# Sync-queue schedule of the attention and recurrent stages: prologue loads, output stores moved to the sync engine, and per-step engine order

A Trainium2 kernel in raw Bass, reviewed for correctness before it was run.

## The reference

~~~python
import jax, jax.numpy as jnp
from jax import lax
import numpy as np
D_MODEL = 1024
BATCH = 1
SEQ = 2048
DEPTH = 2
CHUNK = 64
N_MIXERS = 2
N_ATTN_LAYERS = (DEPTH + 1) // 2
N_RNN_LAYERS = DEPTH // 2
ATTN_HEADS = 16
ATTN_HEAD_DIM = D_MODEL // ATTN_HEADS
ATTN_WIDTH = ATTN_HEADS * ATTN_HEAD_DIM
Q_BLOCK = 128
RNN_WIDTH = D_MODEL
RNN_BLOCK_WIDTH = 256
RNN_BLOCKS = RNN_WIDTH // RNN_BLOCK_WIDTH
CONV_WIDTH = 4
LRU_C = 8.0
DEEPNORM_ALPHA = (2.0 * DEPTH) ** 0.25
DEEPNORM_BETA = (8.0 * DEPTH) ** -0.25
LN_EPS = 1e-5
kernel_name = "fox_rglru_deepnorm_hybrid"
def layer_norm(x, g, b):
    xf = x.astype(jnp.float32)
    mu = jnp.mean(xf, axis=-1, keepdims=True)
    var = jnp.mean(jnp.square(xf - mu), axis=-1, keepdims=True)
    y = (xf - mu) * lax.rsqrt(var + LN_EPS) * g.astype(jnp.float32) + b.astype(jnp.float32)
    return y.astype(x.dtype)
def forgetting_attention(x, w_in, b_f, w_out):
    B, S, _ = x.shape
    H, Dh = ATTN_HEADS, ATTN_HEAD_DIM
    proj = jnp.einsum("bsd,de->bse", x, w_in)
    q, k, v, gate = jnp.split(proj[..., :4 * ATTN_WIDTH], 4, axis=-1)
    f_logit = proj[..., 4 * ATTN_WIDTH:].astype(jnp.float32) + b_f.astype(jnp.float32)
    cum = jnp.cumsum(jax.nn.log_sigmoid(f_logit), axis=1).transpose(0, 2, 1)
    def heads(t):
        return t.reshape(B, S, H, Dh).transpose(0, 2, 1, 3)
    q = heads(q) * (Dh ** -0.5)
    k = heads(k)
    v = heads(v)
    outs = []
    for blk in range(S // Q_BLOCK):
        q0 = blk * Q_BLOCK
        q1 = q0 + Q_BLOCK
        s = jnp.einsum("bhqd,bhkd->bhqk", q[:, :, q0:q1], k[:, :, :q1]).astype(jnp.float32)
        s = s + cum[:, :, q0:q1, None] - cum[:, :, None, :q1]
        causal = (q0 + jnp.arange(Q_BLOCK))[:, None] >= jnp.arange(q1)[None, :]
        p = jax.nn.softmax(jnp.where(causal, s, -jnp.inf), axis=-1)
        outs.append(jnp.einsum("bhqk,bhkd->bhqd", p.astype(v.dtype), v[:, :, :q1]))
    o = jnp.concatenate(outs, axis=2).transpose(0, 2, 1, 3).reshape(B, S, ATTN_WIDTH)
    return jnp.einsum("bse,ed->bsd", o * jax.nn.silu(gate), w_out)
def rglru_block(x, w_in, conv_w, conv_b, w_a, b_a, w_i, b_i, lam, w_out):
    B, S, _ = x.shape
    proj = jnp.einsum("bsd,de->bse", x, w_in)
    u, gate = jnp.split(proj, 2, axis=-1)
    u_pad = jnp.pad(u, ((0, 0), (CONV_WIDTH - 1, 0), (0, 0)))
    u = conv_b + sum(u_pad[:, tap:tap + S] * conv_w[tap] for tap in range(CONV_WIDTH))
    ub = u.reshape(B, S, RNN_BLOCKS, RNN_BLOCK_WIDTH)
    r = jax.nn.sigmoid(jnp.einsum("bsnc,ncd->bsnd", ub, w_a).reshape(B, S, RNN_WIDTH) + b_a)
    i = jax.nn.sigmoid(jnp.einsum("bsnc,ncd->bsnd", ub, w_i).reshape(B, S, RNN_WIDTH) + b_i)
    log_a = -LRU_C * r.astype(jnp.float32) * jax.nn.softplus(-lam.astype(jnp.float32))
    a = jnp.exp(log_a)
    bterm = jnp.sqrt(-jnp.expm1(2.0 * log_a)) * (i * u).astype(jnp.float32)
    def combine(left, right):
        a1, b1 = left
        a2, b2 = right
        return a1 * a2, a2 * b1 + b2
    _, h = lax.associative_scan(combine, (a, bterm), axis=1)
    y = h.astype(x.dtype) * jax.nn.silu(gate)
    return jnp.einsum("bse,ed->bsd", y, w_out)
def setup_inputs(seed: int = 0) -> dict:
    key = jax.random.key(seed)
    ks = jax.random.split(key, 16)
    nA, nR = N_ATTN_LAYERS, N_RNN_LAYERS
    f32 = jnp.float32
    x = jax.random.normal(ks[0], (BATCH, SEQ, D_MODEL), f32)
    ln_g = 1.0 + 0.02 * jax.random.normal(ks[1], (DEPTH, D_MODEL), f32)
    ln_b = 0.02 * jax.random.normal(ks[2], (DEPTH, D_MODEL), f32)
    attn_w_in = jax.random.normal(ks[3], (nA, D_MODEL, 4 * ATTN_WIDTH + ATTN_HEADS), f32) * D_MODEL ** -0.5
    attn_b_f = jax.random.uniform(ks[4], (nA, ATTN_HEADS), f32, 1.0, 4.0)
    attn_w_out = jax.random.normal(ks[5], (nA, ATTN_WIDTH, D_MODEL), f32) * (ATTN_WIDTH ** -0.5 * DEEPNORM_BETA)
    rnn_w_in = jax.random.normal(ks[6], (nR, D_MODEL, 2 * RNN_WIDTH), f32) * D_MODEL ** -0.5
    rnn_conv_w = jax.random.normal(ks[7], (nR, CONV_WIDTH, RNN_WIDTH), f32) * CONV_WIDTH ** -0.5
    rnn_conv_b = 0.02 * jax.random.normal(ks[8], (nR, RNN_WIDTH), f32)
    rnn_w_a = jax.random.normal(ks[9], (nR, RNN_BLOCKS, RNN_BLOCK_WIDTH, RNN_BLOCK_WIDTH), f32) * RNN_BLOCK_WIDTH ** -0.5
    rnn_b_a = 0.02 * jax.random.normal(ks[10], (nR, RNN_WIDTH), f32)
    rnn_w_i = jax.random.normal(ks[11], (nR, RNN_BLOCKS, RNN_BLOCK_WIDTH, RNN_BLOCK_WIDTH), f32) * RNN_BLOCK_WIDTH ** -0.5
    rnn_b_i = 0.02 * jax.random.normal(ks[12], (nR, RNN_WIDTH), f32)
    a0 = jax.random.uniform(ks[13], (nR, RNN_WIDTH), f32, 0.9, 0.999)
    rnn_lambda = jnp.log(a0) - jnp.log1p(-a0)
    rnn_w_out = jax.random.normal(ks[14], (nR, RNN_WIDTH, D_MODEL), f32) * (RNN_WIDTH ** -0.5 * DEEPNORM_BETA)
    return {
        "x": x, "ln_g": ln_g, "ln_b": ln_b,
        "attn_w_in": attn_w_in, "attn_b_f": attn_b_f, "attn_w_out": attn_w_out,
        "rnn_w_in": rnn_w_in, "rnn_conv_w": rnn_conv_w, "rnn_conv_b": rnn_conv_b,
        "rnn_w_a": rnn_w_a, "rnn_b_a": rnn_b_a, "rnn_w_i": rnn_w_i, "rnn_b_i": rnn_b_i,
        "rnn_lambda": rnn_lambda, "rnn_w_out": rnn_w_out,
    }
def reference(x, ln_g, ln_b, attn_w_in, attn_b_f, attn_w_out, rnn_w_in, rnn_conv_w,
              rnn_conv_b, rnn_w_a, rnn_b_a, rnn_w_i, rnn_b_i, rnn_lambda, rnn_w_out):
    for layer in range(DEPTH):
        idx = layer // N_MIXERS
        if layer % N_MIXERS == 0:
            h = forgetting_attention(x, attn_w_in[idx], attn_b_f[idx], attn_w_out[idx])
        else:
            h = rglru_block(x, rnn_w_in[idx], rnn_conv_w[idx], rnn_conv_b[idx],
                            rnn_w_a[idx], rnn_b_a[idx], rnn_w_i[idx], rnn_b_i[idx],
                            rnn_lambda[idx], rnn_w_out[idx])
        x = layer_norm(DEEPNORM_ALPHA * x + h, ln_g[layer], ln_b[layer])
    return x
_drawn_inputs = setup_inputs
def setup_inputs(seed=0):
    import zlib
    import numpy as np
    out = dict(_drawn_inputs(seed))
    spreads = {}
    factors = {'rnn_conv_b': 5.87, 'rnn_b_a': 64.0, 'rnn_b_i': 55.859}
    for name, (base, spread) in spreads.items():
        noise = np.random.default_rng([zlib.crc32(name.encode()), seed]).standard_normal(out[name].shape)
        drawn = base * np.exp(spread * noise) if base else spread * noise
        out[name] = __import__('jax').numpy.asarray(drawn.astype(out[name].dtype))
    for name, factor in factors.items():
        out[name] = (out[name] * factor).astype(out[name].dtype)
    return out
~~~

## The kernel before

This version passed the check below.

Parts that the change does not touch are left out, as marked.

~~~python
from contextlib import ExitStack
import concourse.bass as bass
from concourse import mybir
P = 128
BANK = 512
ALU = mybir.AluOpType
ACT = mybir.ActivationFunctionType
F32 = mybir.dt.float32
F32R = mybir.dt.float32r
BF16 = mybir.dt.bfloat16
AX_X = mybir.AxisListType.X
HEADS = 16
HEAD_DIM = 64
CONV_WIDTH = 4
LRU_C = 8.0
LN_EPS = 1e-5
ALPHA = (2.0 * 2) ** 0.25
STRIP = 256
MASKED = 1e30
class Alloc:
    def __init__(self, nc, ctx, stage):
        self.nc, self.ctx, self.stage = nc, ctx, stage
    def sb(self, name, shape, dt=F32):
        return self.ctx.enter_context(self.nc.sbuf_tensor(f"{self.stage}_{name}", shape, dt))
    def ps(self, name, shape, dt=F32):
        return self.ctx.enter_context(self.nc.psum_tensor(f"{self.stage}_{name}", shape, dt))
    def sem(self, name):
        return self.nc.alloc_semaphore(f"{self.stage}_{name}")
def raw(ap):
    return ap.bitcast(F32)
def project(nc, stage, x, w, groups, gate_bias=None, cum=None):
    S, D = x.shape
    KC = D // P
    ST = S // P
    NS = S // BANK
    TILES = 8
    RING = 4
    w_v = w.rearrange("(c p) f -> p c f", p=P)
    with ExitStack() as ctx:
# ... lines 40 to 80 left out
        def _(sp):
            def load_x(i, u):
                sp.dma_start(xin[u], x[bass.ds((i * RING + u) * P, P), :]).then_inc(x_loaded[u], 16)
            def load_strip(u):
                sp.dma_start(wst[:, u, :, :], w_v[:, :, groups[0][1] + u * STRIP:groups[0][1] + (u + 1) * STRIP])\
# ... lines 86 to 99 left out
            for g, (kind, col, n, dst) in enumerate(groups):
                nxt = groups[g + 1][1] if g + 1 < len(groups) else None
                assert n % 2 == 0 and n >= 4
                def strip(j, u, load_col):
                    js = first_strip[g] + j
                    if load_col is not None:
                        sp.wait_ge(w_split, js + 1)
                        sp.dma_start(wst[:, u, :, :], w_v[:, :, bass.ds(load_col, STRIP)]).then_inc(w_loaded[u], 16)
                    for q in range(TILES):
                        s = q % RING
# ... lines 110 to 113 left out
                        if kind == "split":
                            sp.dma_start(dst[:, bass.ds(j * STRIP + m * P, P), c * BANK:(c + 1) * BANK]
                                         .rearrange("t p s -> p t s"), raw(stg[:, s, :, :])).then_inc(stored[s], 16)
                        elif kind == "rows":
                            hs = STRIP // HEAD_DIM
                            out = dst[q * 2 * P:(q + 1) * 2 * P, bass.ds(j * hs, hs), :]
                            sp.dma_start(out.rearrange("(t p) h e -> p t (h e)", t=2),
                                         raw(stg[:, s, :, :])).then_inc(stored[s], 16)
                        else:
                            sp.dma_start(dst[bass.ds(j * STRIP + m * P, P), c * BANK:(c + 1) * BANK],
                                         raw(stg[:, s, 0, :])).then_inc(stored[s], 16)
                with sp.Fori(0, n // 2 - 1) as i:
                    for u in range(2):
# ... lines 127 to 131 left out
            for s in range(RING):
                sp.wait_ge(stored[s], 16 * total_strips * TILES // RING + 16)
        @block.gpsimd
        def _(pool):
# ... lines 136 to 206 left out
        def _(act):
# ... lines 208 to 230 left out
            for g, (kind, col, n, dst) in enumerate(groups):
                func = ACT.Silu if kind == "silu" else ACT.Copy
                scale = -HEAD_DIM ** -0.5 if kind == "split" and g == 0 else 1.0
                with act.Fori(0, n // 2) as i:
                    for q in range(2 * TILES):
                        t, s = (first_strip[g] + 2 * i) * TILES + q, q % RING
                        act.wait_ge(products, t + 1 + 2 * TILES)
                        uses = (first_strip[g] + 2 * i) * (TILES // RING) + q // RING
                        act.wait_ge(stored[s], 16 * uses + 16)
                        out = raw(stg[:, s, 0, :]) if kind in ("plain", "silu") else halves(kind, s)[0]
                        nc.scalar.activation(out, source(kind, s), func, scale=scale).then_inc(evac_h, 1)
        @block.vector
        def _(dve):
# ... lines 244 to 265 left out
            if cum is not None:
                nc.vector.memset(fo, 0.0).then_inc(f_dve, 1)
                for n in range(NS):
# ... lines 269 to 271 left out
                    if n:
                        nc.vector.tensor_copy(last[:, 0:1], fcum[:, BANK - 1:BANK]).then_inc(f_dve, 1)
                    else:
                        nc.vector.memset(last[:, 0:1], 0.0).then_inc(f_dve, 1)
                    dve.wait_ge(f_dve, 6 * n + 3)
                    nc.vector.tensor_tensor_scan(fcum, fe, fo, last[:, 0:1], ALU.add, ALU.add).then_inc(f_scan, 1)
                    dve.wait_ge(f_scan, n + 1)
                    nc.vector.tensor_copy(f_out[n][0].bitcast(F32R), fcum).then_inc(f_dve, 1)
# ... lines 280 to 315 left out
def attend(nc, stage, qs, ks, vs, gs, cum, ys):
    S = qs.shape[2]
    D = qs.shape[1]
    QT = S // P
    GT = QT // 2
    GW = 2 * P
    STEPS = 2 * QT
    GROUPS = 2 * GT
    PAIRS = D // HEAD_DIM // 2
    PB = BANK // P
    n_chunks = [(s % QT) // PB + 1 for s in range(STEPS)]
    first = [sum(n_chunks[:s]) for s in range(STEPS)]
    CH = sum(n_chunks)
    ROWS = 4
    TURN_LAG = 2
    SB, TB = 2, 4
# ... lines 332 to 336 left out
    with ExitStack() as ctx:
# ... lines 338 to 361 left out
        ops = [a.ps(f"ops{i}", [P, 2, GW]) for i in range(2)]
        waited = a.sem("waited")
        const_ready = a.sem("const_ready")
        ones_ready = a.sem("ones_ready")
# ... lines 366 to 385 left out
        def _(sp):
            def head_rows(h):
                return slice(h * HEAD_DIM, (h + 1) * HEAD_DIM) if isinstance(h, int) else bass.ds(h * HEAD_DIM, HEAD_DIM)
            def load_head(it, hp):
                h = 2 * it + hp
                rows = head_rows(h)
                one = bass.ds(h, 1) if not isinstance(h, int) else slice(h, h + 1)
                wait(sp, scored, chunks_before(it, QT * (hp + 1)) - CH if hp == 0 else it * CH)
                wait(sp, weighed, it * GROUPS - GT if hp == 0 else it * GROUPS)
                sp.sem_inc(waited, 1)
                lo, hi = slice(0, HEAD_DIM), slice(HEAD_DIM, P)
                A = HEAD_DIM
# ... lines 398 to 405 left out
                sp.dma_start(raw(val[hp][:, :, :]), vs[:, one, :].rearrange("(t p) h e -> p t (h e)", p=P))\
                    .then_inc(val_loaded[hp], 16)
            def load_gate(it, g):
                h = 2 * it + g // GT
                rows = head_rows(h)
                wait(sp, scaled, it * GROUPS + g - 3)
                sp.sem_inc(waited, 1)
                c = g % GT * GW
                sp.dma_start(gate[:, g % 4, :], gs[rows, c:c + GW]).then_inc(gate_loaded[g % 4], 16)
            def pair(it, last):
                for g in range(GROUPS):
                    if not (last and g + 2 >= GROUPS):
                        load_gate(it, g + 2)
                    h = 2 * it + g // GT
                    rows = head_rows(h)
                    wait(sp, y_ready, it * GROUPS + g + 1)
                    sp.sem_inc(waited, 1)
                    c = g % GT * GW
                    sp.dma_start(ys[0, rows, c:c + GW], raw(yh[:, g % 2, :])).then_inc(y_stored[g % 2], 16)
                    sp.dma_start(ys[1, rows, c:c + GW], raw(yl[:, g % 2, :])).then_inc(y_stored[g % 2], 16)
                    if g == 0:
                        load_head(it, 1)
                    if g == GT and not last:
                        load_head(it + 1, 0)
            load_head(0, 0)
            load_gate(0, 0)
            load_gate(0, 1)
            pair(0, False)
            with sp.Fori(1, PAIRS - 1) as it:
                pair(it, False)
            pair(PAIRS - 1, True)
            for i in range(2):
                sp.wait_ge(y_stored[i], 16 * GROUPS * PAIRS)
        @block.gpsimd
        def _(pool):
            for t in (ident, identb, mask):
                nc.gpsimd.memset(t[:, :], 0.0).then_inc(const_ready, 1)
            pool.wait_ge(const_ready, 3)
            for t in (ident, identb):
                nc.gpsimd.affine_select(out=t[:, :], in_=t[:, :], compare_op=ALU.not_equal, fill=1.0, base=0,
                                        pattern=[[-1, P]], channel_multiplier=1).then_inc(const_ready, 1)
            nc.gpsimd.affine_select(out=mask[:, :], in_=mask[:, :], compare_op=ALU.is_ge, fill=MASKED, base=0,
                                    pattern=[[-1, P]], channel_multiplier=1).then_inc(const_ready, 1)
            def pair(it):
                for g in range(GROUPS):
                    n = it * GROUPS + g
                    b = g % 2
                    wait(pool, gate_loaded[g % 4], 16 * (it * (GROUPS // 4) + g // 4 + 1))
                    wait(pool, summed, n + 1)
                    nc.gpsimd.tensor_tensor(scale[:, b, :], scale[:, b, :], gate[:, g % 4, :], ALU.mult)\
                        .then_inc(scaled, 1)
                    wait(pool, y_stored[b], 32 * (it * (GROUPS // 2) + g // 2))
                    wait(pool, scaled, n + 1)
                    wait(pool, y_ready, n)
                    nc.gpsimd.tensor_tensor(yh[:, b, :], att[:, b, :], scale[:, b, :], ALU.mult).then_inc(gated, 1)
# ... lines 461 to 463 left out
            pair(0)
            with pool.Fori(1, PAIRS) as it:
                pair(it)
        @block.tensor
        def _(pe):
            pe.wait_ge(const_ready, 6)
            def score(it, s, j):
# ... lines 471 to 479 left out
                K = HEAD_DIM + 4
# ... lines 481 to 495 left out
            def weigh(it, g, lo, hi):
                hp, gh, b = g // GT, g % GT, g % 2
                KT = 2 * gh + 2
# ... lines 499 to 515 left out
            def step(it, s, begun):
# ... lines 517 to 521 left out
                KT = 2 * (w_g % GT) + 2
# ... lines 523 to 545 left out
        def _(act):
# ... lines 547 to 562 left out
            def move(it, g):
# ... lines 564 to 567 left out
                nc.scalar.activation(scale[:, b, :], ops[b][0:HEAD_DIM, 1, :], ACT.Copy).then_inc(moved, 1)
            def step(it, s, begun):
                def at(d, run):
                    n = s - d
# ... lines 572 to 587 left out
        def _(dve):
# ... lines 589 to 612 left out
            def add(it, g):
                b = g % 2
                wait(dve, moved, 2 * (it * GROUPS + g) + 2)
                nc.vector.tensor_tensor(att[:, b, :], ops[b][0:HEAD_DIM, 0, :], low_sum[:, b, :], ALU.add)\
                    .then_inc(summed, 1)
            def step(it, s, begun):
                def at(d, run):
                    n = s - d
# ... lines 621 to 644 left out
def merge(nc, stage, ys, w_out, x, ln_g, ln_b, out):
    S, D = x.shape
    KC, ST = D // P, S // P
    DH = D // BANK
    RING = 4
    YW = 2 * P
    y_v = ys.rearrange("l (c p) s -> p l c s", p=P)
    w_v = w_out.rearrange("(c p) d -> p c d", p=P)
    with ExitStack() as ctx:
# ... lines 654 to 682 left out
        def _(sp):
# ... lines 684 to 688 left out
            for u in range(RING):
                sp.dma_start(xt[:, u, :], x[u * P:(u + 1) * P, :]).then_inc(x_loaded[u], 16)
            for v, row in ((gain, ln_g), (shift, ln_b)):
                sp.dma_start(v[:, :], row.partition_broadcast(P)).then_inc(p_loaded, 16)
            def tiles(it, last):
                for u in range(RING):
                    n = it * RING + u
                    sp.wait_ge(shifted, n + 1)
                    sp.dma_start(out[bass.ds(n * P, P), :], xt[:, u, :]).then_inc(stored[u], 16)
                    if not last:
                        if u % 2 == 1:
                            b = u // 2
                            sp.dma_start(raw(yin[b][:, :, :, :]), y_v[:, :, :, bass.ds((n + 3) * P, YW)])\
                                .then_inc(y_loaded[b], 16)
                        sp.wait_ge(stored[u], 16 * (it + 1))
                        sp.dma_start(xt[:, u, :], x[bass.ds((n + RING) * P, P), :]).then_inc(x_loaded[u], 16)
            with sp.Fori(0, ST // RING - 1) as it:
                tiles(it, False)
            tiles(ST // RING - 1, True)
            for u in range(RING):
                sp.wait_ge(stored[u], 16 * (ST // RING))
        @block.gpsimd
        def _(pool):
            pool.wait_ge(p_loaded, 32)
            with pool.Fori(0, ST // RING) as it:
                for u in range(RING):
                    n = it * RING + u
                    pool.wait_ge(normed, n + 1)
                    nc.gpsimd.tensor_tensor(xt[:, u, :], xt[:, u, :], gain[:, :], ALU.mult).then_inc(gained, 1)
                    pool.wait_ge(gained, n + 1)
                    nc.gpsimd.tensor_tensor(xt[:, u, :], xt[:, u, :], shift[:, :], ALU.add).then_inc(shifted, 1)
        @block.tensor
        def _(pe):
# ... lines 722 to 775 left out
def recur(nc, stage, us, gs, conv_w, conv_b, w_a, b_a, w_i, b_i, lam, w_out, x, ln_g, ln_b, out):
    D, S = us.shape
    BLOCKS = w_a.shape[0]
    CT = D // BLOCKS // P
    KT = D // P
    W = 2 * P
    FT = KT // 2
    NB = BLOCKS // 2
    STEPS = 4
    TURNS = S // W * 2 // STEPS
    DH = D // BANK
    SLOTS = 4
    PIECES = BLOCKS + KT
    HALO = CONV_WIDTH - 1
    NPAR = CONV_WIDTH + 4
# ... lines 791 to 793 left out
    with ExitStack() as ctx:
# ... lines 795 to 798 left out
        o_l = a.sb("o_l", [P, KT, D], F32R)
        xt = a.sb("xt", [P, SLOTS, D])
        gain = a.sb("gain", [P, D])
        shift = a.sb("shift", [P, D])
# ... lines 803 to 812 left out
        uc = [a.sb(f"uc{i}", [P, FT, W]) for i in range(2)]
        uh = a.sb("uh", [P, FT, W], F32R)
        ul = a.sb("ul", [P, FT, W], F32R)
        gate = [a.sb(f"gate{i}", [P, FT, W]) for i in range(2)]
        r_ = [a.sb(f"r{i}", [P, FT, W]) for i in range(2)]
        a_ = [a.sb(f"a{i}", [P, FT, W]) for i in range(2)]
        q_ = a.sb("q", [P, FT, W])
        i_ = [a.sb(f"i{i}", [P, FT, W]) for i in range(2)]
        h_ = [a.sb(f"h{i}", [P, FT, W]) for i in range(2)]
        yh = a.sb("yh", [P, FT, W], F32R)
        yl = a.sb("yl", [P, FT, W], F32R)
        gps = a.ps("gps", [P, 2, FT, W])
        ops = [a.ps(f"ops{i}", [P, DH, BANK]) for i in range(2)]
        w_loaded = [a.sem(f"w_loaded{i}") for i in range(SLOTS)]
        w_split = a.sem("w_split")
        rows_loaded = a.sem("rows_loaded")
        p_loaded = a.sem("p_loaded")
        u_loaded = [a.sem(f"u_loaded{i}") for i in range(2)]
        g_loaded = [a.sem(f"g_loaded{i}") for i in range(2)]
        x_loaded = [a.sem(f"x_loaded{i}") for i in range(SLOTS)]
        stored = [a.sem(f"stored{i}") for i in range(SLOTS)]
        freed = a.sem("freed")
        waited = a.sem("waited")
        const_ready = a.sem("const_ready")
        par_turned = a.sem("par_turned")
        par_ready = a.sem("par_ready")
        par_act = a.sem("par_act")
        par_own = a.sem("par_own")
        decay_ready = a.sem("decay_ready")
        clear = a.sem("clear")
        tapped = a.sem("tapped")
        convolved = a.sem("convolved")
        u_split = a.sem("u_split")
        gates = a.sem("gates")
        sig = a.sem("sig")
        decayed = a.sem("decayed")
        squared = a.sem("squared")
        inputs = a.sem("inputs")
        rest = a.sem("rest")
        rooted = a.sem("rooted")
        fed = a.sem("fed")
        scanned = a.sem("scanned")
        gated = a.sem("gated")
# ... lines 856 to 862 left out
        normed = a.sem("normed")
        scaled = a.sem("scaled")
        block = ctx.enter_context(nc.Block())
        def each(it, s, begun, d, run):
            n = s - d
            if 0 <= n < STEPS:
                run(it, n)
            elif n < 0 and begun:
                run(it - 1, n + STEPS)
        def all_steps(engine, step):
            for s in range(STEPS):
                step(0, s, False)
            with engine.Fori(1, TURNS) as it:
                for s in range(STEPS):
                    step(it, s, True)
            for s in range(STEPS, 2 * STEPS):
                step(TURNS - 1, s, False)
        def slots(s):
            return range(s // 2 * 2, s // 2 * 2 + 2)
        def features(s):
            return slice(s % 2 * FT, (s % 2 + 1) * FT)
        def column(v, s, t):
            k = s % 2 * FT + t
            return v[:, k:k + 1]
        @block.sync
        def _(sp):
# ... lines 889 to 893 left out
            def load_piece(k):
                slot = k % SLOTS
                wait(sp, w_split, 2 * (k - SLOTS) + 2)
                if k < BLOCKS:
                    for g, w in enumerate((w_a, w_i)):
                        dst = xt[:, slot, g * CT * CT * P:(g + 1) * CT * CT * P].rearrange("p (c d) -> p c d", c=CT)
                        sp.dma_start(dst, w[k].rearrange("(c p) d -> p c d", p=P)).then_inc(w_loaded[slot], 16)
                else:
                    sp.dma_start(xt[:, slot, :], o_v[:, k - BLOCKS, :]).then_inc(w_loaded[slot], 16)
            def load_u(it, s):
                b = s % 2
                wait(sp, convolved, (it * STEPS + s - 1) * FT * HALO)
                sp.sem_inc(waited, 1)
                if isinstance(it, int) and it == 0 and s < 2:
                    sp.dma_start(u[b][:, :, HALO:], u_v[:, features(s), 0:W]).then_inc(u_loaded[b], 16)
                else:
                    pos = bass.ds((2 * it + s // 2) * W - HALO, HALO + W)
                    sp.dma_start(u[b][:, :, :], u_v[:, features(s), pos]).then_inc(u_loaded[b], 16)
            def load_gate(it, s):
                b = s % 2
                wait(sp, y_split, 2 * (it * STEPS + s - 1))
                sp.sem_inc(waited, 1)
                sp.dma_start(gate[b][:, :, :], g_v[:, features(s), bass.ds((2 * it + s // 2) * W, W)])\
                    .then_inc(g_loaded[b], 16)
            def load_x(it, s):
                if s % 2 == 0:
                    return
                wait(sp, w_split, 2 * PIECES)
                wait(sp, freed, 2 * it + s // 2 + 1)
                sp.sem_inc(waited, 1)
                for k in slots(s):
                    sp.dma_start(xt[:, k, :], x[bass.ds((SLOTS * it + k) * P, P), :]).then_inc(x_loaded[k], 16)
            def step(it, s, begun):
                each(it, s, begun, 0, load_u)
                each(it, s, begun, 1, load_gate)
                each(it, s, begun, 3, load_x)
            load_u(0, 0)
            for k in range(BLOCKS):
                load_piece(k)
            load_u(0, 1)
            for k in range(BLOCKS, PIECES):
                load_piece(k)
            for v, row in ((gain, ln_g), (shift, ln_b)):
                sp.dma_start(v[:, :], row.partition_broadcast(P)).then_inc(p_loaded, 16)
            for s in range(STEPS):
                if s >= 2:
                    load_u(0, s)
                each(0, s, False, 1, load_gate)
                each(0, s, False, 3, load_x)
            with sp.Fori(1, TURNS) as it:
                for s in range(STEPS):
                    step(it, s, True)
            for s in range(STEPS, 2 * STEPS):
                step(TURNS - 1, s, False)
            for k in range(SLOTS):
                sp.wait_ge(stored[k], 16 * TURNS)
        @block.gpsimd
        def _(pool):
            pool.sem_inc(freed, 2)
            for b in range(2):
                nc.gpsimd.memset(u[b][:, :, 0:HALO], 0.0).then_inc(clear, 1)
                nc.gpsimd.memset(h_[b][:, :, W - 1:W], 0.0).then_inc(clear, 1)
            nc.gpsimd.memset(ident[:, :], 0.0).then_inc(const_ready, 1)
            pool.wait_ge(const_ready, 1)
            nc.gpsimd.affine_select(out=ident[:, :], in_=ident[:, :], compare_op=ALU.not_equal, fill=1.0, base=0,
                                    pattern=[[-1, P]], channel_multiplier=1).then_inc(const_ready, 1)
            def feed(it, s):
                b, n = s % 2, it * STEPS + s
                wait(pool, sig, 2 * FT * (n + 1))
                nc.gpsimd.tensor_tensor(i_[b][:, :, :], i_[b][:, :, :], uc[b][:, :, :], ALU.mult).then_inc(inputs, 1)
            def gating(it, s):
                b, n = s % 2, it * STEPS + s
                wait(pool, g_loaded[b], 16 * (it * (STEPS // 2) + s // 2 + 1))
                wait(pool, scanned, (n + 1) * FT)
                nc.gpsimd.tensor_tensor(gate[b][:, :, :], h_[b][:, :, :], gate[b][:, :, :], ALU.mult).then_inc(gated, 1)
            def finish(it, s):
                if s % 2 == 0:
                    return
                if isinstance(it, int) and it == 0:
                    wait(pool, p_loaded, 32)
                for k in slots(s):
                    n = it * SLOTS + k
                    wait(pool, normed, n + 1)
                    nc.gpsimd.tensor_tensor(xt[:, k, :], xt[:, k, :], gain[:, :], ALU.mult).then_inc(scaled, 1)
                    wait(pool, scaled, 2 * n + 1)
                    nc.gpsimd.tensor_tensor(xt[:, k, :], xt[:, k, :], shift[:, :], ALU.add).then_inc(scaled, 1)
                    wait(pool, scaled, 2 * n + 2)
                    pool.dma_start(out[bass.ds(n * P, P), :], xt[:, k, :]).then_inc(stored[k], 16)
                for k in slots(s):
                    wait(pool, stored[k], 16 * (it + 1))
                pool.sem_inc(freed, 1)
            def step(it, s, begun):
                each(it, s, begun, 2, gating)
                each(it, s, begun, 1, feed)
                each(it, s, begun, 4, finish)
            all_steps(pool, step)
        @block.tensor
        def _(pe):
            pe.wait_ge(rows_loaded, 80)
            pe.wait_ge(const_ready, 2)
            nc.tensor.transpose(gps[:, 0, 0, 0:NPAR * KT], rows[:, :], ident[0:NPAR * KT, 0:NPAR * KT])\
                .then_inc(par_turned, 1)
            pe.wait_ge(par_ready, 1)
            def gate_products(it, s):
                n = it * STEPS + s
                if isinstance(it, int) and it == 0:
                    wait(pe, w_split, 2 * NB * (s % 2 + 1))
                wait(pe, u_split, 2 * n + 2)
                wait(pe, sig, 2 * FT * n)
                for k in range(2):
                    for t in range(FT):
                        j, d = s % 2 * NB + t // CT, t % CT
                        for c in range(CT):
                            for m, (wt, ut) in enumerate(((w_h, uh), (w_h, ul), (w_l, uh))):
                                mm = nc.tensor.matmul(gps[:, k, t, :], wt[:, j, k, c, d * P:(d + 1) * P],
# ... lines 1009 to 1011 left out
            def merge_products(it, s):
# ... lines 1013 to 1026 left out
                mm.then_inc(merged, 1)
            def step(it, s, begun):
                each(it, s, begun, 0, gate_products)
                each(it, s, begun, 3, merge_products)
            all_steps(pe, step)
        TAP, CB, BA, BI, LAM = 0, CONV_WIDTH, CONV_WIDTH + 1, CONV_WIDTH + 2, CONV_WIDTH + 3
        T_ABS, T_EXP, T_ONE, T_LN, T_DIFF, T_SAME, T_REC, T_SP = range(8)
        @block.scalar
        def _(act):
# ... lines 1036 to 1040 left out
            nc.scalar.activation(tiny[:, T_LN, :], tiny[:, T_ONE, :], ACT.Ln).then_inc(par_act, 1)
            def tap(it, s):
                n, b = it * STEPS + s, s % 2
                wait(act, u_loaded[b], 16 * (it * (STEPS // 2) + s // 2 + 1))
                wait(act, inputs, n - 1)
                for t in range(FT):
                    nc.scalar.activation(uc[b][:, t, :], u[b][:, t, HALO:], ACT.Identity,
                                         bias=column(par[:, CB, :], s, t),
                                         scale=column(par[:, CONV_WIDTH - 1, :], s, t)).then_inc(tapped, 1)
            def nonlinear(it, s):
                n, b = it * STEPS + s, s % 2
                if isinstance(it, int) and n == 0:
# ... lines 1053 to 1059 left out
                wait(act, sig, 2 * FT * n + FT)
                for t in range(FT):
                    nc.scalar.activation(a_[b][:, t, :], r_[b][:, t, :], ACT.Exp,
                                         scale=column(ndecay, s, t)).then_inc(decayed, 1)
                wait(act, decayed, 2 * FT * n + FT)
                for t in range(FT):
                    nc.scalar.activation(r_[b][:, t, :], r_[b][:, t, :], ACT.Tanh,
                                         scale=column(decay, s, t)).then_inc(decayed, 1)
                wait(act, rest, n)
                nc.scalar.activation(q_[:, :, :], a_[b][:, :, :], ACT.Square).then_inc(squared, 1)
            def root(it, s):
                n, b = it * STEPS + s, s % 2
                wait(act, rest, n + 1)
                nc.scalar.activation(r_[b][:, :, :], r_[b][:, :, :], ACT.Sqrt).then_inc(rooted, 1)
            def deviation(it, s):
                if s % 2 == 1:
                    for k in slots(s):
                        act.wait_ge(stat, (it * SLOTS + k + 1) * (DH + 2))
                        nc.scalar.activation(rstd[:, k % 2, 0:1], mean_var[:, k % 2, 1:2], ACT.Sqrt)\
                            .then_inc(dev_ready, 1)
            def step(it, s, begun):
                each(it, s, begun, 2, root)
                each(it, s, begun, 4, deviation)
                each(it, s, begun, 0, tap)
                each(it, s, begun, 1, nonlinear)
            all_steps(act, step)
        @block.vector
        def _(dve):
            dve.wait_ge(par_turned, 1)
            nc.vector.tensor_copy(par[:, :, :], gps[:, 0, 0, 0:NPAR * KT].rearrange("p (k t) -> p k t", k=NPAR))\
                .then_inc(par_ready, 1)
            seq = [0]
            def own(ins):
                seq[0] += 1
                ins.then_inc(par_own, 1)
                dve.wait_ge(par_own, seq[0])
            T = lambda k: tiny[:, k, :]
            dve.wait_ge(par_act, 2)
            nc.vector.tensor_scalar(T(T_ONE), T(T_EXP), 1.0, None, ALU.add).then_inc(par_ready, 1)
            dve.wait_ge(par_ready, 2)
            own(nc.vector.tensor_scalar(T(T_DIFF), T(T_ONE), -1.0, None, ALU.add))
            own(nc.vector.tensor_scalar(T(T_SAME), T(T_DIFF), 0.0, None, ALU.is_equal))
            own(nc.vector.tensor_tensor(T(T_DIFF), T(T_DIFF), T(T_SAME), ALU.add))
            own(nc.vector.reciprocal(T(T_REC), T(T_DIFF)))
            dve.wait_ge(par_act, 3)
            own(nc.vector.tensor_tensor(T(T_SAME), T(T_LN), T(T_SAME), ALU.add))
# ... lines 1106 to 1111 left out
            def split_piece(k):
                loads = sum(2 if m < BLOCKS else 1 for m in range(k % SLOTS, k + 1, SLOTS))
                dve.wait_ge(w_loaded[k % SLOTS], 16 * loads)
                if k < BLOCKS:
                    hi, lo = (w[:, k, :, :, :].rearrange("p g c d -> p (g c d)") for w in (w_h, w_l))
                else:
                    hi, lo = (w[:, k - BLOCKS, :] for w in (o_h, o_l))
                nc.vector.tensor_copy(hi, xt[:, k % SLOTS, :]).then_inc(w_split, 1)
                dve.wait_ge(w_split, 2 * k + 1)
                nc.vector.tensor_tensor(lo, xt[:, k % SLOTS, :], raw(hi), ALU.subtract).then_inc(w_split, 1)
            def convolve(it, s):
                n, b = it * STEPS + s, s % 2
                for tap in range(HALO):
                    for t in range(FT):
                        if tap == 0:
                            wait(dve, tapped, n * FT + t + 1)
                            if t == 0 and isinstance(it, int) and n == 0:
                                dve.wait_ge(clear, 4)
                        else:
                            wait(dve, convolved, (n * HALO + tap - 1) * FT + t + 1)
                        nc.vector.scalar_tensor_tensor(out=uc[b][:, t, :], in0=u[b][:, t, tap:tap + W],
                                                       scalar=column(par[:, tap, :], s, t), in1=uc[b][:, t, :],
# ... lines 1134 to 1140 left out
            def remainder(it, s):
# ... lines 1142 to 1144 left out
                nc.vector.scalar_tensor_tensor(out=r_[b][:, :, :], in0=q_[:, :, :], scalar=1.0, in1=r_[b][:, :, :],
                                               op0=ALU.add, op1=ALU.mult).then_inc(rest, 1)
            def scan(it, s):
                n, b = it * STEPS + s, s % 2
                wait(dve, rooted, n + 1)
# ... lines 1150 to 1156 left out
            def split_y(it, s):
# ... lines 1158 to 1162 left out
                nc.vector.tensor_tensor(yl[:, :, :], gate[b][:, :, :], raw(yh[:, :, :]), ALU.subtract)\
                    .then_inc(y_split, 1)
            def residual(it, s):
                if s % 2 == 0:
                    return
                wait(dve, merged, it * STEPS + s + 1)
                for k in slots(s):
                    n, b = it * SLOTS + k, k % 2
                    wait(dve, x_loaded[k], 16 * (it + 1))
                    row = xt[:, k, :].rearrange("p (h d) -> p h d", h=DH)
                    nc.vector.scalar_tensor_tensor(out=row, in0=row, scalar=ALPHA, in1=ops[b][:, :, :],
                                                   op0=ALU.mult, op1=ALU.add).then_inc(summed, 1)
                for k in slots(s):
                    n, b = it * SLOTS + k, k % 2
                    row = xt[:, k, :].rearrange("p (h d) -> p h d", h=DH)
                    wait(dve, summed, n + 1)
                    for h in range(DH):
                        nc.vector.bn_stats(stats[:, b, h, :], row[:, h, :]).then_inc(stat, 1)
                    wait(dve, stat, n * (DH + 2) + DH)
                    dve.sem_inc(gathered, 1)
                    nc.vector.bn_aggr(mean_var[:, b, :], stats[:, b, :, :]).then_inc(stat, 1)
                    wait(dve, stat, n * (DH + 2) + DH + 1)
                    nc.vector.tensor_scalar(mean_var[:, b, 1:2], mean_var[:, b, 1:2], LN_EPS, None, ALU.add)\
                        .then_inc(stat, 1)
            def normalize(it, s):
                if s % 2 == 0:
                    return
                for k in slots(s):
                    n, b = it * SLOTS + k, k % 2
                    wait(dve, dev_ready, n + 1)
                    nc.vector.reciprocal(rstd[:, b, 1:2], rstd[:, b, 0:1]).then_inc(inverted, 1)
                    wait(dve, inverted, n + 1)
                    nc.vector.tensor_scalar(xt[:, k, :], xt[:, k, :], mean_var[:, b, 0:1], rstd[:, b, 1:2],
                                            ALU.subtract, ALU.mult).then_inc(normed, 1)
            def step(it, s, begun):
                each(it, s, begun, 4, residual)
                each(it, s, begun, 2, scan)
                each(it, s, begun, 0, convolve)
                each(it, s, begun, 3, split_y)
                if isinstance(it, int) and it == 0 and s < STEPS:
                    for k in range(2):
                        split_piece(BLOCKS + 2 * s + k)
                each(it, s, begun, 4, normalize)
                each(it, s, begun, 1, remainder)
            for k in range(BLOCKS):
                split_piece(k)
            all_steps(dve, step)
_INS = ["x", "ln_g", "ln_b", "attn_w_in", "attn_b_f", "attn_w_out", "rnn_w_in", "rnn_conv_w", "rnn_conv_b",
        "rnn_w_a", "rnn_b_a", "rnn_w_i", "rnn_b_i", "rnn_lambda", "rnn_w_out"]
def build(nc, t, out):
    _, S, D = t["x"].shape
    x = t["x"].rearrange("b s d -> (b s) d")
    out = out.rearrange("b s d -> (b s) d")
    def dram(name, shape):
        return nc.dram_tensor(name, shape, F32, kind="Internal").ap()
    qs, ks, ys = (dram(n, (2, D, S)) for n in ("q_halves", "k_halves", "y_halves"))
    vs = dram("v_halves", (S, HEADS, 2 * HEAD_DIM))
    gs, us = dram("gate_path", (D, S)), dram("u_path", (D, S))
    cum = dram("forget_sums", (4, HEADS, S))
    x1 = dram("x1", (S, D))
    n = D // STRIP
    project(nc, "pa", x, t["attn_w_in"][0], [("split", 0, n, qs), ("split", D, n, ks), ("rows", 2 * D, n, vs),
                                              ("silu", 3 * D, n, gs)], t["attn_b_f"][0], cum)
    attend(nc, "at", qs, ks, vs, gs, cum, ys)
# ... lines 1227 to 1230 left out
def kernel(**inputs):
    import numpy as _np
    import concourse.bacc as _bacc
    from concourse import mybir as _mybir
    from concourse.bass_utils import run_bass_kernel_spmd as _run
    nc = _bacc.Bacc("TRN2", target_bir_lowering=False, num_devices=1)
    arrays, args = {}, {}
    for name in _INS:
        v = _np.ascontiguousarray(inputs[name])
        arrays[f"in_{name}"] = v
        args[name] = nc.dram_tensor(f"in_{name}", v.shape, _mybir.dt.from_np(v.dtype), kind="ExternalInput").ap()
    out = nc.dram_tensor("out", inputs["x"].shape, F32, kind="ExternalOutput").ap()
    build(nc, args, out)
    r = _run(nc, [arrays], core_ids=[0])
    return r.results[0]["out"]
~~~

## The change

The change tidies how data is queued on the sync engine and rebalances the recurrent stage. In `recur`, output stores move from the gpsimd queue to `sp`, the `freed` handshake is replaced by a primed `stored[k]` count, and `load_u` is issued one step earlier so that the convolution input is ready sooner. The order of work inside each step on gpsimd, scalar and vector is rearranged so that the critical chain goes first. The opening loads of `attend` on the sync queue are trimmed in the same pass.

~~~diff
--- before.py
+++ after.py
@@ -427,9 +427,8 @@
                         load_head(it, 1)
                     if g == GT and not last:
                         load_head(it + 1, 0)
             load_head(0, 0)
-            load_gate(0, 0)
             load_gate(0, 1)
             pair(0, False)
             with sp.Fori(1, PAIRS - 1) as it:
                 pair(it, False)
@@ -830,9 +829,8 @@
         u_loaded = [a.sem(f"u_loaded{i}") for i in range(2)]
         g_loaded = [a.sem(f"g_loaded{i}") for i in range(2)]
         x_loaded = [a.sem(f"x_loaded{i}") for i in range(SLOTS)]
         stored = [a.sem(f"stored{i}") for i in range(SLOTS)]
-        freed = a.sem("freed")
         waited = a.sem("waited")
         const_ready = a.sem("const_ready")
         par_turned = a.sem("par_turned")
         par_ready = a.sem("par_ready")
@@ -918,39 +916,54 @@
             def load_x(it, s):
                 if s % 2 == 0:
                     return
                 wait(sp, w_split, 2 * PIECES)
-                wait(sp, freed, 2 * it + s // 2 + 1)
+                for k in slots(s):
+                    wait(sp, stored[k], 16 * it + 16)
                 sp.sem_inc(waited, 1)
                 for k in slots(s):
                     sp.dma_start(xt[:, k, :], x[bass.ds((SLOTS * it + k) * P, P), :]).then_inc(x_loaded[k], 16)
-            def step(it, s, begun):
-                each(it, s, begun, 0, load_u)
+            def store(it, s):
+                if s % 2 == 0:
+                    return
+                for k in slots(s):
+                    n = it * SLOTS + k
+                    wait(sp, scaled, 2 * n + 2)
+                    sp.sem_inc(waited, 1)
+                    sp.dma_start(out[bass.ds(n * P, P), :], xt[:, k, :]).then_inc(stored[k], 16)
+            def step(it, s, begun, last=False):
+                if s + 1 < STEPS:
+                    load_u(it, s + 1)
+                elif not last:
+                    load_u(it + 1, 0)
                 each(it, s, begun, 1, load_gate)
                 each(it, s, begun, 3, load_x)
+                each(it, s, begun, 4, store)
+            for k in range(SLOTS):
+                sp.sem_inc(stored[k], 16)
             load_u(0, 0)
             for k in range(BLOCKS):
                 load_piece(k)
             load_u(0, 1)
             for k in range(BLOCKS, PIECES):
                 load_piece(k)
             for v, row in ((gain, ln_g), (shift, ln_b)):
                 sp.dma_start(v[:, :], row.partition_broadcast(P)).then_inc(p_loaded, 16)
-            for s in range(STEPS):
-                if s >= 2:
-                    load_u(0, s)
-                each(0, s, False, 1, load_gate)
-                each(0, s, False, 3, load_x)
-            with sp.Fori(1, TURNS) as it:
+            for s in range(1, STEPS):
+                step(0, s, False)
+            with sp.Fori(1, TURNS - 1) as it:
                 for s in range(STEPS):
                     step(it, s, True)
+            for s in range(STEPS):
+                step(TURNS - 1, s, True, True)
             for s in range(STEPS, 2 * STEPS):
-                step(TURNS - 1, s, False)
+                each(TURNS - 1, s, False, 1, load_gate)
+                each(TURNS - 1, s, False, 3, load_x)
+                each(TURNS - 1, s, False, 4, store)
             for k in range(SLOTS):
-                sp.wait_ge(stored[k], 16 * TURNS)
+                sp.wait_ge(stored[k], 16 * TURNS + 16)
         @block.gpsimd
         def _(pool):
-            pool.sem_inc(freed, 2)
             for b in range(2):
                 nc.gpsimd.memset(u[b][:, :, 0:HALO], 0.0).then_inc(clear, 1)
                 nc.gpsimd.memset(h_[b][:, :, W - 1:W], 0.0).then_inc(clear, 1)
             nc.gpsimd.memset(ident[:, :], 0.0).then_inc(const_ready, 1)
@@ -976,16 +989,11 @@
                     wait(pool, normed, n + 1)
                     nc.gpsimd.tensor_tensor(xt[:, k, :], xt[:, k, :], gain[:, :], ALU.mult).then_inc(scaled, 1)
                     wait(pool, scaled, 2 * n + 1)
                     nc.gpsimd.tensor_tensor(xt[:, k, :], xt[:, k, :], shift[:, :], ALU.add).then_inc(scaled, 1)
-                    wait(pool, scaled, 2 * n + 2)
-                    pool.dma_start(out[bass.ds(n * P, P), :], xt[:, k, :]).then_inc(stored[k], 16)
-                for k in slots(s):
-                    wait(pool, stored[k], 16 * (it + 1))
-                pool.sem_inc(freed, 1)
             def step(it, s, begun):
+                each(it, s, begun, 1, feed)
                 each(it, s, begun, 2, gating)
-                each(it, s, begun, 1, feed)
                 each(it, s, begun, 4, finish)
             all_steps(pool, step)
         @block.tensor
         def _(pe):
@@ -1077,12 +1085,12 @@
                         act.wait_ge(stat, (it * SLOTS + k + 1) * (DH + 2))
                         nc.scalar.activation(rstd[:, k % 2, 0:1], mean_var[:, k % 2, 1:2], ACT.Sqrt)\
                             .then_inc(dev_ready, 1)
             def step(it, s, begun):
+                each(it, s, begun, 0, tap)
                 each(it, s, begun, 2, root)
+                each(it, s, begun, 1, nonlinear)
                 each(it, s, begun, 4, deviation)
-                each(it, s, begun, 0, tap)
-                each(it, s, begun, 1, nonlinear)
             all_steps(act, step)
         @block.vector
         def _(dve):
             dve.wait_ge(par_turned, 1)
@@ -1194,15 +1202,15 @@
                     wait(dve, inverted, n + 1)
                     nc.vector.tensor_scalar(xt[:, k, :], xt[:, k, :], mean_var[:, b, 0:1], rstd[:, b, 1:2],
                                             ALU.subtract, ALU.mult).then_inc(normed, 1)
             def step(it, s, begun):
-                each(it, s, begun, 4, residual)
-                each(it, s, begun, 2, scan)
                 each(it, s, begun, 0, convolve)
                 each(it, s, begun, 3, split_y)
+                each(it, s, begun, 4, residual)
                 if isinstance(it, int) and it == 0 and s < STEPS:
                     for k in range(2):
                         split_piece(BLOCKS + 2 * s + k)
+                each(it, s, begun, 2, scan)
                 each(it, s, begun, 4, normalize)
                 each(it, s, begun, 1, remainder)
             for k in range(BLOCKS):
                 split_piece(k)
~~~

## The check

The check is the build for the chip, then a run in the instruction-level simulator with its race detector on. The run must end, and the outputs must be finite and agree with the reference within bounds. The ways it can end:

A. it passes
B. a data race: two accesses to the same memory (SBUF, PSUM or DRAM) that nothing orders, a PSUM bank conflict among them
C. a semaphore race: a wait that different increments can meet, or an increment or clear that is not ordered with a wait and can change what the wait sees
D. deadlock or hang: instructions wait on each other for ever, whether the build finds the cycle, the simulator stops, or the run times out
E. NaN or inf turns up in an output or on the way
F. wrong values: finite, but they differ from the reference by more than the check allows
G. a read of memory that was never written or still holds another tile's data, or an access out of bounds
H. the build refuses the kernel: no space, an operand or instruction that the hardware rules do not allow, or a check of the builder such as low-precision accumulation
I. the chip stops the program with an error

## The review, before the run

**Sizes.** With S = 2048, `attend` has QT = 16, GT = 8, GROUPS = 16 and PAIRS = 8. In `recur`, TURNS = 4, STEPS = 4, FT = 4 and HALO = 3.

**`attend`, gate ring (least trusted place).** The ring has four slots, and `load_gate(it, g)` fills slot `g % 4` and adds 16 to `gate_loaded[g % 4]`. `pair` only loads ahead, with `load_gate(it, g + 2)`. Inside `pair(0)` the first group loaded is therefore 2, and groups 0 and 1 must come from the prologue. The prologue now holds only `load_head(0, 0)` and `load_gate(0, 1)`, so no code loads group 0.

The consumer is gpsimd: `wait(pool, gate_loaded[g % 4], 16 * (it * (GROUPS // 4) + g // 4 + 1))`. At it = 0, g = 0 it needs `gate_loaded[0] >= 16`. The next load into slot 0 is group 4, which `sp` issues at g = 2 of `pair(0)`.

Tracing `sp`:
- At g = 0 it issues gate 2, then reaches `wait(sp, y_ready, it * GROUPS + g + 1)`, which is `y_ready >= 1`.
- `y_ready` counts finished output groups. Group 0 is finished only after gpsimd multiplies `scale` by `gate` and then forms `yh`.
- gpsimd is parked before that multiply, on `gate_loaded[0]`.
- `sp` would have to pass `y_ready >= 1` and `y_ready >= 2` before issuing gate 4.

This is a closed cycle between `sp` and gpsimd. `load_head(0, 1)` comes after the same wait, so the other engines stall too.

Could omitted code raise `gate_loaded[0]`? The old count was exact: groups 0, 4, 8, 12 give four loads per pair, matching `it * (GROUPS // 4) + g // 4 + 1`. A hidden extra increment would have released the old waits early, and that version passed. The wait value is 16, so a helper that skips non-positive values does not skip it. Even if group 4 did arrive, every later slot-0 count would be one load short.

**`recur`, `stored` and `xt`.** `sp.sem_inc(stored[k], 16)` primes each slot. `load_x` waits for `16 * it + 16`, meaning `it` finished stores, so turn 0 passes at once and later turns wait for the previous store. The final wait `16 * TURNS + 16` = 80 equals 16 + 4·16. `project` has the same +16 in its waits.

**`recur`, store against gpsimd.** `store` waits `scaled >= 2 * n + 2`, which covers the gain multiply and the shift add of tile n. No later gpsimd write reaches that slot until `load_x` has waited for the store. A tile's add and the next tile's multiply share `scaled`, but both come from gpsimd in program order; small residual doubt.

**`recur`, `load_u`.** Step n issues the load for n + 1 and waits for `convolved >= n * 12`, so step n − 1 is done with that buffer. The prologue loads steps 0 and 1; `step(0, 1)` loads 2, and so on. The last turn passes `last=True`, so nothing past step 15 is loaded. `Fori(1, 3)` plus the peeled last turn covers turns 1 to 3.

**`recur`, step orders.** At pipeline step m, gpsimd runs `feed(m-1)`, `gating(m-2)`, `finish(m-4)`. Scalar runs `tap(m)`, `root(m-2)`, `nonlinear(m-1)`, `deviation(m-4)`. Vector runs `convolve(m)`, `split_y(m-3)`, `residual(m-4)`, `scan(m-2)`, `normalize(m-4)`, `remainder(m-1)`. `root(m-2)` needs `rest` from vector step m − 1, and `residual(m-4)` needs `merged` from tensor step m − 1. `tap(m)` needs `inputs` from gpsimd step m − 1. No cycle was found here.

**`freed`.** Its allocation and all visible uses are gone.

**Build and numerics.** No operand, shape, dtype or arithmetic changes. `attend` runs before `recur`, so its stall comes first.

Chances: A 2%, B 1%, C 1%, D 93%, E 0.5%, F 1%, G 0.5%, H 0.5%, I 0.5%.

Forecast: D

## The result

The version deadlocked.

~~~text
DeadlockException: Deadlock detected!
simulate(): machine quiescent with 34 timeline(s) still parked — deadlock:
  core 0 I-4037: parked on SemWait { wait: SyncWait { sync_type: semaphore, id: 153, ant_name: Some("at_y_ready"), wait_mode: sem_ge_imm, wait_value: Some(1), wait_reg: None }, receive_overhead_ns: 0 }
  core 0 I-4678: parked on SemWait { wait: SyncWait { sync_type: semaphore, id: 134, ant_name: Some("at_gate_loaded0"), wait_mode: sem_ge_imm, wait_value: Some(16), wait_reg: None }, receive_overhead_ns: 8 }
  core 0 I-5360: parked on DeviceAcquire { device: Engine { engine: PE, component: WAIT_STAGE }, role: OTHER, parts: DeviceParts { mask: 65535, mode: 0 } }
  core 0 I-5360: parked on SemWait { wait: SyncWait { sync_type: semaphore, id: 141, ant_name: Some("at_scores_out"), wait_mode: sem_ge_imm, wait_value: Some(22), wait_reg: None }, receive_overhead_ns: 29 }
  core 0 I-5361: parked on DeviceAcquire { device: Engine { engine: PE, component: WAIT_STAGE }, role: OTHER, parts: DeviceParts { mask: 65535, mode: 0 } }
  core 0 I-5362: parked on DeviceAcquire { device: Engine { engine: PE, component: WAIT_STAGE }, role: OTHER, parts: DeviceParts { mask: 65535, mode: 0 } }
  core 0 I-5363: parked on DeviceAcquire { device: Engine { engine: PE, component: WAIT_STAGE }, role: OTHER, parts: DeviceParts { mask: 65535, mode: 0 } }
  core 0 I-5364: parked on DeviceAcquire { device: Engine { engine: PE, component: WAIT_STAGE }, role: OTHER, parts: DeviceParts { mask: 65535, mode: 0 } }
  core 0 I-5366: parked on DeviceAcquire { device: Engine { engine: PE, component: WAIT_STAGE }, role: OTHER, parts: DeviceParts { mask: 65535, mode: 0 } }
  core 0 I-5367: parked on DeviceAcquire { device: Engine { engine: PE, component: WAIT_STAGE }, role: OTHER, parts: DeviceParts { mask: 65535, mode: 0 } }
  core 0 I-5368: parked on DeviceAcquire { device: Engine { engine: PE, component: WAIT_STAGE }, role: OTHER, parts: DeviceParts { mask: 65535, mode: 0 } }
  core 0 I-7580: parked on SemWait { wait: SyncWait { sync_type: semaphore, id: 153, a
~~~

## The repair

A later version passed the same check. Against the failing version:

~~~diff
--- before.py
+++ after.py
@@ -422,18 +422,19 @@
                     sp.sem_inc(waited, 1)
                     c = g % GT * GW
                     sp.dma_start(ys[0, rows, c:c + GW], raw(yh[:, g % 2, :])).then_inc(y_stored[g % 2], 16)
                     sp.dma_start(ys[1, rows, c:c + GW], raw(yl[:, g % 2, :])).then_inc(y_stored[g % 2], 16)
                     if g == 0:
                         load_head(it, 1)
                     if g == GT and not last:
                         load_head(it + 1, 0)
             load_head(0, 0)
+            load_gate(0, 0)
             load_gate(0, 1)
             pair(0, False)
             with sp.Fori(1, PAIRS - 1) as it:
                 pair(it, False)
             pair(PAIRS - 1, True)
             for i in range(2):
                 sp.wait_ge(y_stored[i], 16 * GROUPS * PAIRS)
         @block.gpsimd
         def _(pool):
~~~

## Why

**The lines.** The fault is the deleted `load_gate(0, 0)` in the sync prologue of `attend`. The other prologue loads, `load_head(0, 0)` and `load_gate(0, 1)`, stayed. Inside `pair`, the only gate load is `load_gate(it, g + 2)`, so the first group that `pair(0, False)` can load is group 2. No printed line then loads group 0.

**Code order on each engine, first pair (it = 0).**

1. On `sp`: `load_head(0, 0)`, `load_gate(0, 1)`, then in `pair` at g = 0 `load_gate(0, 2)`, then `wait(sp, y_ready, it * GROUPS + g + 1)`, which is `y_ready >= 1`.
2. Still on `sp`, and later: the stores of `ys` for g = 0, `load_head(0, 1)`, all of g = 1 with `y_ready >= 2`, and only at g = 2 the call `load_gate(0, 4)`. That is the next load into slot 0, since it fills `gate[:, g % 4, :]`.
3. On gpsimd, at g = 0: `wait(pool, gate_loaded[g % 4], 16 * (it * (GROUPS // 4) + g // 4 + 1))`, which is `gate_loaded[0] >= 16`. Only after it come the multiply of `scale` by `gate` (which raises `scaled`) and the write of `yh` (which raises `gated`).

So gpsimd waits for a load into slot 0. The first one left in the program stands behind `sp`'s wait for `y_ready >= 1`, and the later ones stand behind it. That count stands for finished output of group 0, which needs the `yh` that gpsimd has not written. The cycle is closed.

A second lock would hold even past that point. `load_gate(0, 4)` itself begins with `wait(sp, scaled, it * GROUPS + g - 3)`, which is `scaled >= 1`, again raised by the blocked gpsimd multiply.

**The message.** It prints a wait on `at_y_ready` with value 1 and a wait on `at_gate_loaded0` with value 16. Both are the values worked out above. A tensor-engine entry waits on `at_scores_out` for 22, and further PE instructions are parked in the `WAIT_STAGE` queue behind. These are consistent with a pipeline backing up once group 0 cannot be finished.

**The count over the whole stage.** With PAIRS = 8, slot 0 receives four loads in each of the first seven pairs (groups 4, 8, 12 and the next pair's 0) and three in the last, because `not (last and g + 2 >= GROUPS)` drops its final ones. That is 31. The last wait on that slot is 16 · (7 · 4 + 3 + 1) = 512, or 32 loads. The prologue load is the missing one.

**The repair.** It adds back `load_gate(0, 0)` and changes nothing else. This supplies the data for group 0, and `sp` issues the load that brings `gate_loaded[0]` to 16 before it reaches its first wait on `y_ready`. It cures the fault: no wait is lowered or removed, and the right bytes are in the slot. The changes in `recur` (the `stored` priming, the stores moved to `sp`, the earlier `load_u`, the step orders) are untouched by the repair, and the repaired version passed with them in place. They had no part in this failure.

**Not settled.** The line that raises `y_ready` is left out. Its dependence on `yh` is read from how `sp` stores `yh` and `yl` after waiting for it. The printed message is cut off, so the engine and value of the wait of I-7580 cannot be read. The exact chain that stops PE at 22 lies in left-out lines.

## On a chip

Yes, a chip would hang too: the missing load is missing from the program, and no timing can raise `gate_loaded[0]` while gpsimd is held at its wait for 16. This rests on the code and on the Trainium skill's "Debugging Trainium Hangs", which lists an unsatisfiable set of semaphore waits as a cause of kernel hangs; it was not run on a chip.

## The review in hindsight

The review was right in letter and cause. The deciding step was to ask which call loads each of the first groups: "groups 0 and 1 must come from the prologue", followed by the check that the prologue holds only group 1. It then put `sp` in code order and found group 4's load behind `y_ready >= 1` and `y_ready >= 2`. Its values, 1 and 16, are the ones the tool printed.

It also closed the way out through omitted lines, by noting that the old count of loads was exact and that version passed.

There are two small flaws. It gave "`load_head(0, 1)` comes after the same wait" as the reason the other engines stall; the printed PE entry waits on `at_scores_out` for 22, so the message does not bear that reason out. It also passed over the second lock, the `scaled >= 1` wait inside `load_gate(0, 4)`.

## What to carry to other kernels

When a loop loads `g + 2` ahead, list the first groups its consumer needs and name the prologue call that loads each one. After any edit to a prologue, recount loads against waits for every ring slot; here slot 0 had 31 loads for a wait that needs 32. Then check in code order whether the next load into that slot stands behind a wait that only the starved consumer can satisfy: if it does, one missing load is a deadlock at the first trip.
